# A change to a kernel

A Trainium2 kernel in raw Bass. Each change is traced through the code before it is run; then its result is given, and at the end why.

## The inputs

From the reference program:

~~~python
D_MODEL = 1024
BATCH = 1
SEQ = 512
DEPTH = 1
DEC_BATCH = 8
DEC_SEQ = 8
PAST_LEN = 2048
PAGE_SIZE = 128
SSM_WIDTH = D_MODEL // 2
SSM_GROUP = 16
SSM_GROUPS = SSM_WIDTH // SSM_GROUP
SSM_STATE = 64
DT_MIN = 0.001
DT_MAX = 0.1
SWA_HEADS = 8
SWA_KV_HEADS = 2
SWA_REP = SWA_HEADS // SWA_KV_HEADS
SWA_HEAD_DIM = 64
SWA_WIDTH = SWA_HEADS * SWA_HEAD_DIM
SWA_KV_WIDTH = SWA_KV_HEADS * SWA_HEAD_DIM
WINDOW = 128
REL_BUCKETS = 32
REL_MAX_DIST = 128
MEM_TOKENS = 256
MEM_HEADS = 4
MEM_HEAD_DIM = 128
MEM_WIDTH = MEM_HEADS * MEM_HEAD_DIM
N_BRANCHES = 3
IN_SPLITS = (SSM_WIDTH, SWA_WIDTH, SWA_KV_WIDTH, SWA_KV_WIDTH, MEM_WIDTH)
IN_COLS = sum(IN_SPLITS) + N_BRANCHES * D_MODEL
N_EXPERT_GROUPS = 4
EXPERTS_PER_GROUP = 8
N_EXPERTS = N_EXPERT_GROUPS * EXPERTS_PER_GROUP
TOP_K_IN_GROUP = 2
D_EXPERT = D_MODEL // 4
EPS = 1e-6
NEG_INF = -1e30
kernel_name = 'hybrid_s5_swa_sink_memx_hmoe_step'
~~~

The reference program's inputs, by name, type and shape:

~~~text
x_prompt: float32 [1, 512, 1024]
x_sample: float32 [8, 8, 1024]
cache_swa_k: float32 [1, 8, 128, 2, 64]
cache_swa_v: float32 [1, 8, 128, 2, 64]
state_ssm_re: float32 [1, 8, 32, 64]
state_ssm_im: float32 [1, 8, 32, 64]
cache_mem_k: float32 [1, 8, 256, 4, 128]
cache_mem_v: float32 [1, 8, 256, 4, 128]
mem_prompt: float32 [1, 256, 1024]
norm1_g: float32 [1, 1024]
w_in: float32 [1, 1024, 4864]
lam_re: float32 [1, 32, 64]
lam_im: float32 [1, 32, 64]
log_dt: float32 [1, 32]
bm_re: float32 [1, 32, 64, 16]
bm_im: float32 [1, 32, 64, 16]
cm_re: float32 [1, 32, 16, 64]
cm_im: float32 [1, 32, 16, 64]
d_skip: float32 [1, 512]
w_glu: float32 [1, 512, 512]
b_glu: float32 [1, 512]
sinks: float32 [1, 8]
rel_table: float32 [32, 8]
mem_norm_g: float32 [1, 1024]
w_mem_kv: float32 [1, 1024, 1024]
w_br_ssm: float32 [1, 512, 1024]
w_br_swa: float32 [1, 512, 1024]
w_br_mem: float32 [1, 512, 1024]
w_out: float32 [1, 1024, 1024]
norm2_g: float32 [1, 1024]
w_rg: float32 [1, 1024, 4]
b_rg: float32 [1, 4]
w_rexp: float32 [1, 1024, 32]
b_rexp: float32 [1, 32]
w_e_gate: float32 [1, 32, 1024, 256]
w_e_up: float32 [1, 32, 1024, 256]
w_e_down: float32 [1, 32, 256, 1024]
final_norm_g: float32 [1024]
~~~

## The kernel

This version passes the check below. Parts that the changes do not touch are left out, as marked.

~~~python
from contextlib import ExitStack
# ... lines 2 to 7 stand in the diff
ACT = mybir.ActivationFunctionType
AX = mybir.AxisListType.X
P = 128
D = 1024
KT = D // P
NP_, NB, NQ = 512, 8, 8
T = NP_ + NB * NQ
TT = 5
ROWS = [128, 128, 128, 128, 64]
TH = T // 2
G, CH, ST = 32, 16, 64
L = 8
NC = T // L
# ... lines 21 to 31 left out
WB = 2048
NBLOCKS = 34
RING = 4
# ... lines 35 to 37 left out
O_W = 0
O_X = 8192
O_TH = 12800
O_Z = 17408
O_O = 19712
O_H = O_Z
O_Q = 24320
O_UG = 26624
O_KT = 28928
O_KV = 29504
O_RS, O_EPS, O_KTS = 30784, 30800, 30816
O_ID = 31360
O_ONE = 31488
O_SM = 31616
# ... lines 52 to 58 stand in the diff
S_A8 = 640
S_SC = 768
S_ST = 896
A_VT, A_Y, A_UC, A_TAIL = O_A, O_A + 4096, O_A + 8704, O_A + 12800
A_US = A_TAIL
A_KS = A_TAIL + 2560
A_S = A_TAIL
SLOTS = PC + NB + 1 + NB
A_ZERO = A_TAIL + 5184
A_UP = A_TAIL
A_XR = [O_A + 1024 * t for t in range(4)] + [O_A + 8704]
O_XG, O_DG = O_O, O_UG
A_MK, A_MV = O_A, O_A + 2048
A_MKV, A_KMT, A_SB, A_SKT = O_A + 4096, O_A + 6144, O_A + 7168, O_A + 7444
A_SC, A_PT, A_BI, A_SV, A_SVN = O_A + 8532, O_A + 10580, O_A + 12628, O_A + 14676, O_A + 15700
A_QZ, A_QS, A_SEL = O_A + 16724, O_A + 17748, O_A + 18004
# ... lines 75 to 80 stand in the diff
M_R = O_TH + 2416
M_XG, M_XGT = 22528, 24576
M_THE, M_HID, M_HT, M_YO = 26624, 27136, 27648, 28160
M_IDX = 30208
# ... lines 85 to 94 stand in the diff
        for i in range(first, end + 1):
            chunks += [("gu", i, h, x) for h in range(2) for x in range(2)] if i < end else []
            chunks += [("d", i - 1, 0, x) for x in range(2)] if i > first else []
    return chunks
CHUNKS = plan_chunks()
CHUNK_AT = {name: n for n, name in enumerate(CHUNKS)}
N_MAIN = 6 * NPAIR
# ... lines 102 to 115 left out
assert 10 * OVER <= 40 * TT
assert _at[0] <= O_Z
def plan_jobs():
# ... lines 119 to 122 left out
    jobs += [f"g{j}" for j in range(EARLY)]
    jobs += [f"Z{i}" for i in range(4)] + [f"mm{i}" for i in range(4)] + ["kmT"]
# ... lines 125 to 134 left out
    for t in range(TT - 1):
        jobs += [f"w0{t}"] + ([f"rk{t - 2}"] if t >= 2 else []) + [f"w1{t}"]
        jobs += ([f"x2T{t - 1}"] if t >= 1 else []) + ([f"tb{t - 2}"] if t >= 2 else [])
        jobs += [f"w2{t}"] + ([f"lg{t - 1}"] if t >= 1 else []) + [f"w3{t}"]
    jobs += ["w04", "rk2", "x2T3", "tb2", "w24", "lg3", "x2T4", "lg4", "rk3", "tb3", "rk4", "tb4", "cnt"]
    return {j: i for i, j in enumerate(jobs)}
EARLY = 4
# ... lines 142 to 148 stand in the diff
    return PIECES[first:first + FILL[step]] if step < len(FILL) else PIECES[first:]
def piece_block(piece):
# ... lines 151 to 156 stand in the diff
SAMPLE = [n for n, unit in enumerate(UNITS) if unit[0] in ("ws", "ms")]
SWA = [n for n, unit in enumerate(UNITS) if unit[0] in ("w", "ws")]
J = plan_jobs()
def build(nc, small, ssm, h0, xT, x, memT, mem, wstream, wexp, bias, sbias, skT, sv, mkT, mv, cache_k, cache_v,
          const, rows, wr, out_y, out_kvp, out_mem, out_sk, out_sv, out_ssm):
    u_d = nc.dram_tensor("u_rows", [T, 512], F32)
    k_d = nc.dram_tensor("k_pad", [G, CH, 240], F32)
    kvs_d = nc.dram_tensor("kv_sample", [64, 256], F32)
    x2_d = nc.dram_tensor("xn2_rows", [T, D], F32)
    y_d = nc.dram_tensor("expert_rows", [PAIRS, D], F32)
    def regions(name, dtype):
        tensors = []
        with ExitStack() as stack:
# ... lines 170 to 188 stand in the diff
        ps_ready = sem("ps_ready")
        ps_free = [sem(f"ps_free{i}") for i in range(4)]
        vec_step, act_step = sem("vec_step"), sem("act_step")
        w_ready = [sem(f"w_ready{i}") for i in range(RING)]
# ... lines 193 to 199 stand in the diff
        rs_ready, diag_ready = sem("rs_ready"), sem("diag_ready")
        u_sb, kv_sb, kT_sb, kts_sb, q_sb = (sem(n) for n in ("u_sb", "kv_sb", "kT_sb", "kts_sb", "q_sb"))
        u_out, kvs_out, kz_out = sem("u_out"), sem("kvs_out"), sem("kz_out")
        exp_ssm, trig, ang_ready, par_ready = sem("exp_ssm"), sem("trig"), sem("ang_ready"), sem("par_ready")
        zero_set, y_built, vt_built = sem("zero_set"), sem("y_built"), sem("vt_built")
        ks_sb, vt_sb, ug_sb = sem("ks_sb"), sem("vt_sb"), sem("ug_sb")
        scan, scanned = sem("scan"), sem("scanned")
        yc_sb, gelu_in, gelu_th, zc_ready, z_sb = sem("yc_sb"), sem("gelu_in"), sem("gelu_th"), sem("zc_ready"), sem("z_sb")
        qm_sb, memn, memsq, mkv_sb, kmT_sb, thg_sb, zz_ready = (sem(n) for n in (
            "qm_sb", "memn", "memsq", "mkv_sb", "kmT_sb", "thg_sb", "zz_ready"))
        qz_ready, sel_ready = sem("qz_ready"), sem("sel_ready")
        stat_ready, exp_ready, p_ready, pt_ready, o_sb = (sem(n) for n in (
            "stat_ready", "exp_ready", "p_ready", "pt_ready", "o_sb"))
        ld_kv = [sem(f"ld_kv{i}") for i in range(4)]
        gate_sb, gate_used, h_ready = sem("gate_sb"), sem("gate_used"), sem("h_ready")
        ss2, rt_ready, x2_ready, x2T_sb, gate_d, gate_e, m_onehot, oh_ready, idx_ready = (
# ... lines 216 to 221 stand in the diff
        x2_out = [sem(f"x2_out{i}") for i in range(2)]
        ew_ready = [sem(f"ew_ready{i}") for i in range(NSLOT)]
        ew_used = sem("ew_used")
        xg_ready = [sem(f"xg_ready{i}") for i in range(2)]
        y_sent = [sem(f"y_sent{i}") for i in range(2)]
        xt_ps, xT_sb, gu_ps, th_ready, hid_ready, hT_ps, hT_sb, y_ps, y_copied = (
            sem(n) for n in ("xt_ps", "xT_sb", "gu_ps", "th_ready", "hid_ready", "hT_ps", "hT_sb", "y_ps", "y_copied"))
        ssf, rootf, y_sum, y_done, y_st = (sem(n) for n in ("ssf", "rootf", "y_sum", "y_done", "y_st"))
        out_st = sem("out_st")
        block = ctx.enter_context(nc.Block())
        def pair(job):
            return J[job] % 4
        def filled(eng, job):
            eng.wait_ge(ps_ready, J[job] + 1)
# ... lines 236 to 240 left out
        def gate_slot(j):
            return O_UG + j * T if j < EARLY else O_PW + (j % 3) * T
# ... lines 243 to 257 left out
        @block.sync
        def _(sp):
            sp.dma_start(at(O_SM, (1, N_SMALL)), small).then_inc(ld["small"], 16)
            for s in range(RING):
                sp.dma_start(at(O_W + s * WB, (1, WB)), wstream[s]).then_inc(w_ready[s], 16)
                if s == 0:
                    sp.wait_ge(ld_xT[3], 16)
                if s == 1:
                    for t in range(TT):
                        R = ROWS[t]
                        sp.dma_start(at(A_XR[t], (1, D), pn=R), x[t * 128:t * 128 + R, :]).then_inc(ld_row[t], 16)
                    sp.dma_start(at(A_XR[4], (1, D), p0=64, pn=64), x[512:576, :]).then_inc(ld_row[4], 16)
            with sp.Fori(1, NBLOCKS // RING) as r:
                for s in range(RING):
                    sp.wait_ge(w_used, r * RING + (s + 1 - RING))
                    sp.dma_start(at(O_W + s * WB, (1, WB)), wstream[r * RING + s]).then_inc(w_ready[s], 16)
            for b in range(NBLOCKS // RING * RING, NBLOCKS):
                sp.wait_ge(w_used, b + 1 - RING)
                sp.dma_start(at(O_W + (b % RING) * WB, (1, WB)), wstream[b]).then_inc(w_ready[b % RING], 16)
            def chunk(n, e):
                kind, i, h, x = CHUNKS[n]
                o = 4096 if kind == "d" else 2048 * h
                sp.dma_start(at(SLOTS_E[n % NSLOT], (1, 2048)), wexp[e, :, o:o + 2048]).then_inc(ew_ready[n % NSLOT], 16)
            filled(sp, f"O{len(UNITS) - 1}")
# ... lines 282 to 287 stand in the diff
            for n in range(10, 14):
                sp.wait_ge(w_used, NBLOCKS - 13 + n)
                chunk(n, 2 * CHUNKS[n][1] + CHUNKS[n][3])
            filled(sp, f"lg{TT - 1}")
            sp.wait_ge(x2_out[0], 48)
            sp.wait_ge(x2_out[1], 32)
            for n in range(14, N_MAIN):
                wait_pos(sp, ew_used, n + 1 - NSLOT)
                chunk(n, 2 * CHUNKS[n][1] + CHUNKS[n][3])
            with sp.If(overflow(sp) > 0):
                for n in range(N_MAIN, len(CHUNKS)):
                    j = 2 * (CHUNKS[n][1] - NPAIR) + CHUNKS[n][3]
                    e = sp.value_load(at(M_IDX + 256 + j, (1, 1), pn=1).bitcast(I32), min_val=0, max_val=NE - 1)
                    sp.wait_ge(ew_used, n + 1 - NSLOT)
                    chunk(n, e)
                for s in range(2):
                    sp.wait_ge(y_sent[s], 16 * (NPAIR_ALL // 2))
            for s in range(2):
                sp.wait_ge(y_sent[s], 16 * (NPAIR // 2))
            sp.dma_start(at(M_GF, (1, D)), bass.AP(rows.tensor, rows.offset + D, [[0, P], [1, D]])).then_inc(ld["gf"], 16)
            for t in range(TT):
                R = ROWS[t]
                for k in range(2):
                    sp.dma_start(at(A_WG + t * 2048 + k * D, (1, D), pn=R),
                                 y_d[k * T + t * 128:k * T + t * 128 + R, :]).then_inc(ld_row[t], 16)
            for t in range(TT):
                R = ROWS[t]
                sp.wait_ge(y_done, t + 1)
                sp.dma_start(out_y[t * 128:t * 128 + R, :], at(O_H + t * D, (1, D), pn=R)).then_inc(y_st, 16)
            sp.wait_ge(y_st, 16 * TT)
        @block.tensor
        def _(pe):
            blocks_taken = [0]
            def take(job):
                if J[job] >= 4:
                    pe.wait_ge(ps_free[pair(job)], J[job] // 4)
            def weights():
                b = blocks_taken[0]
                blocks_taken[0] += 1
                pe.wait_ge(w_ready[b % RING], 16 * (b // RING + 1))
                return O_W + (b % RING) * WB
            owed = []
            def signed(ins):
                if owed:
                    ins.then_inc(*owed.pop(0))
# ... lines 333 to 338 stand in the diff
                take(job)
                p = pair(job)
                for half in range(2):
                    for kt in range(kts):
                        if job == "q0" and half == 0:
                            pe.wait_ge(xn_ready, kt + 1)
                        last = mm(pat(p, half * 512, (1, TH)), at(w + kt * wstep, (1, 128)),
                                  at(src + kt * T + half * TH, (1, TH)), start=(kt == 0), stop=(kt == kts - 1))
                return last
            def rows_of(job, off, w, wn, n, src, t, kts=KT, wstep=None, srcw=T):
                wstep = wn if wstep is None else wstep
                R = ROWS[t]
                for kt in range(kts):
                    if job == "u0" and off == 0:
                        pe.wait_ge(gx_ready, kt + 1)
                    last = mm(pat(pair(job), off, (1, n), pn=R), at(src + kt * srcw + t * 128, (1, R)),
                              at(w + kt * wstep, (1, n)), start=(kt == 0), stop=(kt == kts - 1))
                return last
            def side_by_side(job, src, ws):
                for kt in range(KT):
                    for i, (w, n) in enumerate(ws):
                        last = mm(pat(pair(job), 0, (1, n), p0=64 * i, pn=64), at(src + kt * T + 512, (1, 64)),
                                  at(w + kt * 256, (1, n)), start=(kt == 0), stop=(kt == KT - 1))
# ... lines 362 to 370 left out
            for t in range(2, TT - 1):
                take(f"u{t}")
# ... lines 373 to 375 left out
            take("u4")
# ... lines 377 to 379 left out
            take("rsb")
            for t in range(TT):
                R = ROWS[t]
                last = mm(pat(pair("rsb"), t * 128, (1, R)), at(O_ONE, (1, 128), pn=R), at(O_DG + t * 128, (1, R), pn=R),
# ... lines 384 to 386 left out
            for t in range(TT - 1):
                take(f"kv{t}")
                rows_of(f"kv{t}", 0, w, 256, 256, O_XG, t).then_inc(ps_ready, 1)
            take("kv4")
# ... lines 391 to 394 left out
            take("kT")
# ... lines 396 to 399 left out
            for m in range(4):
                if m % 2 == 0:
                    w = weights()
                columns(f"q{m}", w + (m % 2) * 128, 256, O_X, KT).then_inc(ps_ready, 1)
# ... lines 404 to 406 left out
            for i in range(8):
                take(f"K{i}")
                for n in range(4):
                    g = 4 * i + n
                    last = mm(pat(pair(f"K{i}"), n * 128, (1, 128), pn=CH), at(O_TH + 2048 + g * CH, (1, CH)),
# ... lines 412 to 414 left out
            for i in range(4):
                take(f"VT{i}")
                for n in range(8):
                    last = turn_tile(pat(pair(f"VT{i}"), n * 128, (1, 128)),
                                               at(O_O + (8 * i + n) * 128, (1, 128)), ident)
                last.then_inc(ps_ready, 1)
            for i in range(4):
                pe.wait_ge(up_sb, i + 1)
                take(f"U{i}")
# ... lines 424 to 437 left out
            for d in range(8):
                if d % 2 == 0:
                    w = weights()
                columns(f"g0{d}", w + (d % 2) * 128, 256, O_X, KT).then_inc(ps_ready, 1)
                if d % 2:
                    owed.append((w_used, 1))
            for m in range(4):
                if m % 2 == 0:
                    w = weights()
                columns(f"qm{m}", w + (m % 2) * 128, 256, O_X, KT).then_inc(ps_ready, 1)
# ... lines 448 to 451 left out
            for i in range(4):
                take(f"Y{i}")
                for n in range(8):
                    g = 8 * i + n
                    dst = pat(pair(f"Y{i}"), n * 128, (1, 128), pn=NC)
# ... lines 457 to 459 left out
            for j in range(EARLY):
                if j % 2 == 0:
                    w = weights()
                columns(f"g{j}", w + (j % 2) * 128, 256, O_X, KT).then_inc(ps_ready, 1)
# ... lines 464 to 489 left out
            for m in range(4):
                columns(f"G{m}", w + m * 128, 512, O_Z, 4).then_inc(ps_ready, 1)
            owed.append((w_used, 1))
            def scores(n):
# ... lines 494 to 516 left out
                else:
                    pe.wait_ge(qz_ready, 2)
                    for b4 in range(4):
                        pe.wait_ge(ld_kv[b4], 16 * (2 * a + 1))
                    for h in range(MH):
                        for b4 in range(4):
                            last = mm(pat(p, 0, (1, MEM), p0=32 * b4, pn=32), at(A_QZ + (4 * a + b4) * 128 + h * 32, (1, 32)),
                                      at(A_MK + b4 * 1024 + h * MEM, (1, MEM)), start=(h == 0), stop=(h == MH - 1))
                last.then_inc(ps_ready, 1)
            def turn(n):
                kind, a, b = UNITS[n]
                pe.wait_ge(p_ready, n + 1)
                take(f"T{n}")
# ... lines 530 to 536 left out
                elif kind == "ws":
# ... lines 538 to 545 left out
            def outputs(n):
                kind, a, b = UNITS[n]
                pe.wait_ge(pt_ready, n + 1)
                take(f"O{n}")
                p = pair(f"O{n}")
                pt = A_PT + (n % 2) * 1024
                if kind == "w":
                    kbs = 2 if a else 1
                    for kb in range(kbs):
                        for side in range(2):
                            last = mm(pat(p, 0, (1, 256), p0=64 * side, pn=64),
                                      at(O_KV + (a - (kbs - 1) + kb) * 256 + 128 + 64 * b, (1, 64)),
                                      at(pt + kb * 512 + side * 256, (1, 256)), start=(kb == 0), stop=(kb == kbs - 1))
                elif kind == "m":
                    for h in range(MH):
                        for kb in range(2):
                            last = mm(pat(p, h * 128, (1, 128)), at(A_MKV + kb * 1024 + 512 + h * 128, (1, 128)),
                                      at(pt + kb * 512 + h * 128, (1, 128)), start=(kb == 0), stop=(kb == 1))
                elif kind == "ws":
                    pe.wait_ge(ld["svn"], 16)
                    pe.wait_ge(svn_ready, 16)
                    for kv in range(2):
                        for hf in range(2):
                            for b4 in range(4):
                                bb, row = 4 * hf + b4, (kv * 2 + hf) * 128 + b4 * 32
                                dst = pat(p, hf * 128 + kv * 64, (1, 64), p0=32 * b4, pn=32)
                                mm(dst, at(pt + row, (1, 32)), at(A_SV + bb * 128 + kv * 64, (1, 64)), start=True, stop=False)
                            for b4 in range(4):
                                bb, row = 4 * hf + b4, (kv * 2 + hf) * 128 + b4 * 32
                                dst = pat(p, hf * 128 + kv * 64, (1, 64), p0=32 * b4, pn=32)
                                last = mm(dst, at(pt + 512 + row, (1, 32), pn=8),
                                          at(A_SVN + bb * 128 + kv * 64, (1, 64), pn=8), start=False, stop=True)
                else:
                    for b4 in range(4):
                        pe.wait_ge(ld_kv[b4], 16 * (2 * a + 2))
                    for kb in range(2):
                        for b4 in range(4):
                            last = mm(pat(p, 0, (1, 512), p0=32 * b4, pn=32), at(pt + kb * 128 + b4 * 32, (1, 32)),
                                      at(A_MK + b4 * 1024 + kb * 512, (1, 512)), start=(kb == 0), stop=(kb == 1))
                last.then_inc(ps_ready, 1)
            def rotate(n):
                pe.wait_ge(sel_ready, SAMPLE.index(n) + 1)
                take(f"R{n}")
# ... lines 589 to 594 left out
            pe.wait_ge(qm_sb, 4)
            pe.wait_ge(kmT_sb, 1)
            pe.wait_ge(mkv_sb, 4)
            n_units = len(UNITS)
            held, pieces_left = {}, list(PIECES)
            def piece(name):
                kind, n, blk = name[0], int(name[1:].rstrip("ab")), piece_block(name)
# ... lines 602 to 622 stand in the diff
                for b in list(held):
                    if any(piece_block(q) == b for q in pieces_left):
                        break
                    del held[b]
                    done += 1
                if done:
                    owed.append((w_used, done))
            scores(0)
            for n in range(n_units + 1):
                if n + 1 < n_units:
# ... lines 633 to 637 left out
                for q in pieces_at(n):
                    piece(q)
                if n < n_units:
                    turn(n)
            for q in pieces_at(n_units + 1):
                piece(q)
            pe.wait_ge(gate_used, 16)
            def turn_norm(t):
                R = ROWS[t]
                pe.wait_ge(h_ready, 4 * (t + 1))
                take(f"x2T{t}")
                for kt in range(KT):
                    last = turn_tile(pat(pair(f"x2T{t}"), kt * 128, (1, R)),
                                     at(O_H + t * D + kt * 128, (1, 128), pn=R), at(O_ID, (1, R), pn=R))
                last.then_inc(ps_ready, 1)
            def logits(t):
# ... lines 654 to 657 left out
                take(f"lg{t}")
                for kt in range(KT):
                    last = mm(pat(pair(f"lg{t}"), 0, (1, 40), pn=R), at(M_X2T + (t % 2) * 1024 + kt * 128, (1, R)),
                              at(M_WR + kt * 40, (1, 40)), start=(kt == 0), stop=(kt == KT - 1))
                last.then_inc(ps_ready, 1)
            def ranks(t):
                R = ROWS[t]
                pe.wait_ge(m_onehot, t + 1)
                take(f"rk{t}")
                dst = pat(pair(f"rk{t}"), 0, (1, 32), pn=R)
                last = mm(dst, at(R_TRI, (1, R), pn=R), at(R_M + t * 32, (1, 32), pn=R), start=True, stop=(t == 0))
                if t:
                    last = mm(dst, at(O_ONE, (1, R)), at(R_MC + (t - 1) * 32, (1, 32)), start=False, stop=True)
                last.then_inc(ps_ready, 1)
            def table(t):
                R = ROWS[t]
                pe.wait_ge(oh_ready, t + 1)
                take(f"tb{t}")
                for x in range(2):
                    for k in range(2):
                        last = mm(pat(pair(f"tb{t}"), 0, (1, 2 * NPAIR), p0=RB * x, pn=RB),
# ... lines 679 to 683 left out
            for t in range(TT - 1):
                for b in range(4):
                    if t == 0:
                        w_out[b] = weights()
                    take(f"w{b}{t}")
# ... lines 689 to 697 left out
            for b in (0, 2):
                take(f"w{b}4")
# ... lines 700 to 788 left out
        def _(act):
            c = Chain(act, act_step)
            fn = nc.scalar.activation
            for i in range(4):
                act.dma_start(at(O_XG + i * 2 * T, (1, 2 * T)), xT[:, i * 2 * T:(i + 1) * 2 * T]).then_inc(ld_xT[i], 16)
            act.dma_start(at(O_TH, (1, 2048)), ssm).then_inc(ld["ssm"], 16)
            act.dma_start(at(O_ID, (1, 128)), const[:, 0:128]).then_inc(ld["const"], 16)
            act.wait_ge(ld["small"], 16)
            fn(at(O_SM + S_T, (1, 32)), at(O_SM + S_LD, (1, 32)), ACT.Exp).then_inc(exp_ssm, 1)
            act.wait_ge(ang_ready, 1)
            fn(at(O_SM + S_T + 32, (1, 32)), at(O_SM + S_T + 64, (1, 32)), ACT.Exp).then_inc(exp_ssm, 1)
            fn(at(O_SM + S_T + 96, (1, 64)), at(O_SM + S_T + 160, (1, 64)), ACT.Sin).then_inc(trig, 1)
            act.wait_ge(ones_set, 2)
            for t in range(TT):
# ... lines 803 to 805 left out
                fn(at(A_Y, (1, D)), at(A_XR[t], (1, D)), ACT.Square, accum_out=at(O_RS + t, (1, 1))).then_inc(x_sq, 1)
            act.wait_ge(x_sq, TT)
            fn(at(O_RS, (1, TT)), at(O_RS, (1, TT)), ACT.Sqrt, scale=1.0 / D, bias=at(O_EPS, (1, 1))).then_inc(root_ready, 1)
# ... lines 809 to 868 left out
            act.sem_inc(gate_sb, EARLY)
# ... lines 870 to 881 left out
            for t in range(2):
                wait_pos(act, memsq, t)
                fn(at(A_MKV, (1, D)), at(A_MV + t * D, (1, D)), ACT.Square, accum_out=at(O_RS + 8 + t, (1, 1))).then_inc(memsq, 1)
            act.wait_ge(memsq, 2)
            fn(at(O_RS + 8, (1, 2)), at(O_RS + 8, (1, 2)), ACT.Sqrt, scale=1.0 / D, bias=at(O_EPS, (1, 1))).then_inc(root_ready, 1)
            act.wait_ge(rs_ready, 2)
            for i in range(4):
                filled(act, f"mm{i}")
                c.do(fn(at(A_MKV + i * 256, (1, 256)), pat(pair(f"mm{i}"), 0, (1, 256)), ACT.Copy, scale=at(O_RS + 8, (1, 1))))
                copy_out(f"mm{i}", at(A_MKV + 1024 + i * 256, (1, 256)), pat(pair(f"mm{i}"), 512, (1, 256)), mkv_sb,
# ... lines 892 to 894 left out
            for m in range(4):
                filled(act, f"G{m}")
                c.free(fn(at(A_THG + m * T, (TH, 2), (1, TH)), pat(pair(f"G{m}"), 0, (512, 2), (1, TH)), ACT.Tanh, scale=0.5,
                          bias=at(O_SM + S_BG + m, (1, 1))), f"G{m}")
            act.wait_ge(*c.last)
            act.sem_inc(thg_sb, 1)
            def stat(n, k):
                return O_SM + S_ST + (n % 2) * 28 + 4 * k
            def exponentials(n):
# ... lines 904 to 908 left out
                if kind in ("w", "ws"):
                    keys = 136 if kind == "ws" else (256 if a else 128)
                    for m in range(4):
                        fn(at(sc + m * 256, (1, keys)), at(sc + m * 256, (1, keys)), ACT.Exp,
                           bias=at(stat(n, 1) + m, (1, 1)), accum_out=at(stat(n, 3) + m, (1, 1)))
                    fn(at(stat(n, 4), (1, 4)), at(stat(n, 2), (1, 4)), ACT.Exp).then_inc(exp_ready, 1)
                else:
                    for m in range(4 if kind == "m" else 1):
                        ins = fn(at(sc + m * 256, (1, 256)), pat(pair(f"S{n}"), m * 256, (1, 256)), ACT.Exp, scale=MEM_SCALE,
# ... lines 918 to 921 left out
            def turned(n):
# ... lines 923 to 927 left out
                if kind == "ws":
                    c.do(fn(at(pt, (1, 512)), pat(p, 0, (1, 512)), ACT.Copy))
                    ins = fn(at(pt + 512, (1, 512), pn=8), pat(p, 512, (1, 512), pn=8), ACT.Copy)
                else:
                    w = 256 if kind == "ms" else (512 if kind == "w" and a == 0 else 1024)
                    ins = fn(at(pt, (1, w)), pat(p, 0, (1, w)), ACT.Copy)
# ... lines 934 to 936 left out
            def output(n):
# ... lines 938 to 940 left out
                if kind == "w":
                    ins = fn(at(O_O + 2 * b * T + a * 128, (T, 2), (1, 128)), pat(p, 0, (128, 2), (1, 128)), ACT.Copy)
                elif kind == "m":
                    ins = fn(at(O_O + 2304 + a * 128, (T, 4), (1, 128)), pat(p, 0, (128, 4), (1, 128)), ACT.Copy)
                c.free(ins, f"O{n}")
                act.wait_ge(*c.last)
                act.sem_inc(o_sb, 1)
            def rotated(n):
                kind, a, b = UNITS[n]
                if kind == "ms":
                    copy_out(f"R{n}", at(O_O + 2304 + 512 + a * 32, (NQ, 4), (T, 4), (1, NQ)),
                             pat(pair(f"R{n}"), 0, (32, 4), (8, 4), (1, NQ)), o_sb)
                    return
                filled(act, f"R{n}")
                for kv in range(2):
                    for side in range(2):
                        ins = fn(at(O_O + 2 * kv * T + 512, (NQ, NB), (T, 2), (1, NQ), p0=64 * side, pn=64),
                                 pat(pair(f"R{n}"), 8 * side, (32, NB), (16, 2), (1, NQ), p0=64 * kv, pn=64), ACT.Copy)
# ... lines 959 to 962 left out
                act.sem_inc(o_sb, 1)
            def gate_half(name):
                j, half = int(name[1:-1]), "ab".index(name[-1])
                filled(act, name)
                if j >= EARLY + 3:
                    act.wait_ge(gate_used, j - 2)
                c.free(fn(at(gate_slot(j) + half * TH, (1, TH)), pat(pair(name), 0, (1, TH)), ACT.Tanh, scale=0.5), name)
# ... lines 970 to 975 stand in the diff
                if n + 1 < n_units:
                    exponentials(n + 1)
                if n - 2 in SAMPLE:
# ... lines 979 to 987 stand in the diff
                R = ROWS[t]
                if t >= 2:
                    filled(act, f"lg{t - 2}")
                copy_out(f"x2T{t}", at(M_X2T + (t % 2) * 1024, (128, KT), (1, R)),
                         pat(pair(f"x2T{t}"), 0, (128, KT), (1, R)), x2T_sb)
            def shift(b):
                filled(act, f"w{b}4")
                fn(at(M_THE + b * 128, (1, 256), pn=64), pat(pair(f"w{b}4"), 0, (1, 256), p0=64, pn=64), ACT.Copy)\
                    .then_inc(side_ready, 1)
            for t in range(TT):
# ... lines 998 to 1007 left out
                fn(at(M_JUNK, (1, D), pn=R), at(O_H + t * D, (1, D), pn=R), ACT.Square, accum_out=ss).then_inc(ss2, 1)
                act.wait_ge(ss2, t + 1)
                fn(ss, ss, ACT.Sqrt, scale=1.0 / D, bias=at(O_EPS, (1, 1), pn=R)).then_inc(rt_ready, 1)
# ... lines 1011 to 1013 left out
            fn(last, last, ACT.Copy, scale=at(R_SS + 4, (1, 1), pn=ROWS[4])).then_inc(x2_ready, 1)
            act.wait_ge(gate_d, 1)
            fn(at(R_GE, (1, 20)), at(R_GE, (1, 20)), ACT.Exp).then_inc(gate_e, 1)
            fn(at(R_ED, (1, 5)), at(R_ED, (1, 5)), ACT.Exp).then_inc(gate_e, 1)
            def rows_turned(i):
                act.wait_ge(xt_ps, i + 1)
                wait_pos(act, gu_ps, i - 1)
                fn(at(M_XGT + (i % 2) * 1024, (1, 1024)), pat(0, 0, (1, 1024)), ACT.Copy).then_inc(xT_sb, 1)
            def hidden_turned(i):
                act.wait_ge(hT_ps, i + 1)
                wait_pos(act, y_ps, i - 1)
                fn(at(M_HT + (i % 2) * 256, (1, 256)), pat(2, 0, (1, 256)), ACT.Copy).then_inc(hT_sb, 1)
            def gate(i):
                act.wait_ge(gu_ps, i + 1)
                wait_pos(act, hid_ready, i - 1)
                fn(at(M_THE + (i % 2) * 256, (1, 256)), pat(1, (i % 2) * 512, (1, 256)), ACT.Tanh, scale=0.5)\
# ... lines 1030 to 1042 left out
            fn(at(R_SS + 15, (1, 1)), at(O_EPS, (1, 1)), ACT.Sqrt)
            for t in range(TT):
# ... lines 1045 to 1047 left out
                fn(at(M_JUNK, (1, D), pn=R), at(O_H + t * D, (1, D), pn=R), ACT.Square, accum_out=ss).then_inc(ssf, 1)
                act.wait_ge(ssf, t + 1)
                fn(ss, ss, ACT.Sqrt, scale=1.0 / D, bias=at(O_EPS, (1, 1), pn=R)).then_inc(rootf, 1)
        @block.vector
        def _(dve):
            c = Chain(dve, vec_step)
            v = nc.vector
            def sm(k, n=32, p0=0, pn=P):
                return at(O_SM + S_T + 32 * k, (1, n), p0=p0, pn=pn)
# ... lines 1057 to 1066 left out
            for kt in range(KT):
                if kt % 2 == 0:
                    dve.wait_ge(ld_xT[kt // 2], 16)
                c.do(v.tensor_scalar(at(O_XG + kt * T, (1, T)), at(O_XG + kt * T, (1, T)), at(O_SM + S_G1 + kt, (1, 1)), None,
                                     ALU.mult), gx_ready)
            op(v.tensor_scalar(at(O_SM + S_BG, (1, 4)), at(O_SM + S_BG, (1, 4)), 0.5, None, ALU.mult))
# ... lines 1073 to 1157 left out
            for hf in range(2):
                dims = ((144, 16), (CH, 9), (1, CH))
                g0 = 16 * hf
                dst = at(A_Y + g0 * 144, *dims)
# ... lines 1162 to 1234 left out
            def advance(src, dst, k):
                v.tensor_tensor(at(t1, (64, 2), (32, 2), (1, G)), at(O_SM + S_A8, (64, 2), (32, 2), (1, G)),
                                at(A_S + src, (0, 2), (CS, 2), (1, G)), ALU.mult).then_inc(scan, 1)
# ... lines 1238 to 1249 left out
            for n in range(NB):
                src, dst = (64 + n) * G, (73 + n) * G
# ... lines 1252 to 1270 left out
            dve.wait_ge(out_st, 16 * 2)
# ... lines 1272 to 1287 left out
            def maxima(n):
# ... lines 1289 to 1293 left out
                if kind in ("w", "ws"):
# ... lines 1295 to 1302 left out
                    else:
                        keys = 136
                        sc_v = at(sc, (256, 4), (1, keys))
                        sink = at(O_SM + S_SS, (1, 2), (0, 2))
# ... lines 1307 to 1318 left out
                    c.do(v.tensor_tensor(stat(n, 2), sink, stat(n, 0), ALU.subtract), stat_ready)
# ... lines 1320 to 1323 left out
            def divide(n):
                kind, a, b = UNITS[n]
                if kind in ("w", "ws"):
                    dve.wait_ge(exp_ready, SWA.index(n) + 1)
# ... lines 1328 to 1335 left out
                elif kind == "ms":
                    op(v.reciprocal(stat(n, 5, 1), stat(n, 3, 1)))
                    c.do(v.tensor_scalar(stat(n, 6), at(A_SB + 272, (1, 4)), stat(n, 5, 1), None, ALU.mult), p_ready)
                else:
                    keys = 256 if kind == "m" or a else 128
                    op(v.reciprocal(stat(n, 5), stat(n, 3)))
                    c.do(v.tensor_tensor(at(sc, (256, 4), (1, keys)), at(sc, (256, 4), (1, keys)),
                                         at(O_SM + S_ST + (n % 2) * 28 + 20, (1, 4), (0, keys)), ALU.mult), p_ready)
            def select(n):
                k, job, base = SAMPLE.index(n), f"O{n}", O_SM + S_ST + (n % 2) * 28
# ... lines 1346 to 1364 left out
            for kv in range(2):
                for side in range(2):
                    op(v.tensor_copy(at(A_QS + 8 * side, (32, NB), (16, 2), (1, NQ), p0=64 * kv, pn=64),
                                     at(O_Q + 2 * kv * T + 512, (NQ, NB), (T, 2), (1, NQ), p0=64 * side, pn=64)), False)
# ... lines 1369 to 1371 left out
            def piece(name):
# ... lines 1373 to 1375 left out
                m0 = at(O_TH + d * T, (1, T))
                gate = O_TH + d * T if kind == "c" else gate_slot(n)
                if kind == "p":
                    dve.wait_ge(gate_sb, n + 1)
                g2 = at(gate, (TH, 2), (1, TH))
                c.free(v.scalar_tensor_tensor(g2, g2, 1.0, pat(pair(name), 0, (512, 2), (1, TH)), ALU.add, ALU.mult), name)
                if kind == "p":
                    c.settle()
                    if n < 8:
# ... lines 1385 to 1390 stand in the diff
                if n + 1 < n_units:
                    maxima(n + 1)
                if n < n_units:
# ... lines 1394 to 1408 stand in the diff
                c.settle()
                dve.sem_inc(h_ready, 1)
            def add_sides(b):
# ... lines 1412 to 1418 stand in the diff
                c.free(v.scalar_tensor_tensor(h[1], at(M_THE + b * 128, (1, 256), pn=64), 0.5, h[1], ALU.mult, ALU.add), job)
                c.settle()
                dve.sem_inc(h_ready, 2)
            def inverse_norm(t):
                ss = at(R_SS + t, (1, 1), pn=ROWS[t])
                dve.wait_ge(rt_ready, t + 1)
                c.do(v.reciprocal(ss, ss), rs_last if t == TT - 1 else None)
                c.settle()
            def norm(t):
                if t == 0:
# ... lines 1429 to 1431 left out
                    c.do(v.tensor_tensor(at(M_WR, (40, KT), (1, 40)), at(M_WR, (40, KT), (1, 40)), at(M_GT, (1, KT), (0, 40)),
# ... lines 1433 to 1436 left out
                c.do(v.scalar_tensor_tensor(at(M_X2 + (t % 2) * 1024, (1, D)), at(O_H + t * D, (1, D)), at(R_SS + t, (1, 1)),
# ... lines 1438 to 1477 left out
            def add_table(t):
# ... lines 1479 to 1482 left out
                elif t < TT - 1:
# ... lines 1484 to 1488 left out
            def numbers(src, col, n):
                f, z = at(src, (1, n)), at(R_TB + 32, (1, n))
# ... lines 1491 to 1585 left out
            def combine(t):
                R = ROWS[t]
                h = at(O_H + t * D, (1, D), pn=R)
# ... lines 1589 to 1592 left out
            def finish(t):
                R = ROWS[t]
                h = at(O_H + t * D, (1, D), pn=R)
# ... lines 1596 to 1606 left out
        @block.gpsimd
        def _(pool):
            stores = [0]
            def store(dst, src):
                pool.dma_start(dst, src).then_inc(out_st, 16)
# ... lines 1612 to 1631 left out
            for s in range(L):
                pool.dma_start(at(A_VT, (128, G), (1, 128), p0=CH * s, pn=CH),
# ... lines 1634 to 1638 left out
            pool.dma_start(at(A_MK, (1, KT * MEM)), memT).then_inc(ld["memT"], 16)
# ... lines 1640 to 1656 left out
            pool.wait_ge(mkv_sb, 4)
            store(out_mem.rearrange("(t p) f -> p t f", p=128), at(A_MKV, (1024, 2), (1, 1024)))
            for a in range(2):
                for part, src in enumerate((mkT, mv)):
                    if part or a:
                        filled(pool, f"{'S' if part else 'O'}{UNITS.index(('ms', a if part else a - 1, 0))}")
                    for b4 in range(4):
# ... lines 1664 to 1671 stand in the diff
            pool.dma_start(at(R_TRI, (1, N_CONST - 128)), const[:, 128:N_CONST]).then_inc(ld["rows"], 16)
            for t in range(TT):
                R = ROWS[t]
                if t == TT - 1:
                    filled(pool, f"w2{t}")
                    nc.gpsimd.memset(at(M_XG, (1, 2048)), 0.0).then_inc(xg_clear, 1)
                if t == TT - 1:
# ... lines 1679 to 1681 left out
                    nc.gpsimd.tensor_tensor(at(M_X2, (1, D), pn=R), at(O_H + t * D, (1, D), pn=R), at(M_G2, (1, D), pn=R),
# ... lines 1683 to 1716 left out
            pool.wait_ge(out_st, 16 * stores[0])
# ... lines 1718 to 1720 left out
def kernel(**inputs):
# ... lines 1722 to 1730 left out
    small = cat([
        dup(a["lam_re"][0]), dup(a["lam_im"][0]), tile(a["log_dt"][0], (P, 1)),
        a["norm1_g"][0].reshape(KT, P).T, a["mem_norm_g"][0].reshape(KT, P).T, a["b_glu"][0].reshape(4, P).T,
# ... lines 1734 to 1741 left out
    xT = x.reshape(T, KT, P).transpose(2, 1, 0).reshape(P, -1)
    memT = a["mem_prompt"][0].reshape(MEM, KT, P).transpose(2, 1, 0).reshape(P, -1)
    w_in, w_kv = a["w_in"][0], a["w_mem_kv"][0]
    at = np.cumsum([0, 512, 512, 256, 512])
# ... lines 1746 to 1753 left out
    blocks += gate_blocks[:EARLY // 2]
# ... lines 1755 to 1759 left out
    for kind, i in BRANCH_BLOCKS:
# ... lines 1761 to 1810 left out
~~~

## The check

Each version is built for the chip and then run in the instruction-level simulator with its race detector on. The run must end, and the outputs must be finite and agree with the reference within bounds. A version can fail by a data race, a semaphore race, a deadlock, NaN or inf, wrong values, a read of memory that it has not written, or a refusal by the build. The simulator fills memory that was never written with NaN and refuses most reads of bytes that still belong to an earlier tile. The race detector takes semaphore waits and drains, with what follows from them, as order. Queue order serves between TensorE's matmuls and transposes, except in the row-tile case below; on another engine it does not order a compute instruction's write after an earlier compute instruction's read, whatever the distance. It also counts as data races, when nothing orders them, two engines on one PSUM bank and 32-partition quadrant, reads included; two matmuls from different row tiles of one tiling mode into one bank and quadrant; and two Pool instructions in which different Q7 cores both read or both write the same 16 partitions, the cores being counted from each operand's start partition. A wait on an engine's compute instruction covers its earlier compute instructions. Most reads of SBUF or PSUM bytes last written under another tensor's name are refused, padding included.

## Change 1, to the kernel above

~~~diff
--- before.py
+++ after.py
@@ -2,6 +2,7 @@
 import concourse.bass as bass
 from concourse import mybir
 F32 = mybir.dt.float32
+F32R = mybir.dt.float32r
 U32 = mybir.dt.uint32
 I32 = mybir.dt.int32
 ALU = mybir.AluOpType
@@ -52,7 +53,7 @@
 O_PW = 32640
 O_A = 34368
 WORDS = 53136
-REGIONS = [(0, O_TH), (O_TH, O_A), (O_A, WORDS)]
+REGIONS = [(0, O_TH), (O_TH, O_Z), (O_Z, O_A), (O_A, WORDS)]
 S_LR, S_LI, S_LD, S_G1, S_GM, S_BG, S_DS, S_SK, S_SS = 0, 32, 64, 96, 104, 112, 116, 148, 156
 N_SMALL = 158
 S_T = 160
@@ -75,6 +76,10 @@
 A_THG = O_A + 8704
 O_QM = O_O + 2304
 A_WG = O_A
+A_XH, A_OSH, A_OMH = O_A + 12628, O_Z, O_A + 10324
+HI_AT = {("p", 0): O_A, ("p", 1): O_A + 2048, ("g", 3): O_UG, ("g", 4): O_A, ("g", 5): O_UG,
+         ("p", 2): O_A + 4096, ("g", 6): O_A, ("g", 7): O_A + 2048, ("p", 3): O_A + 6144}
+SPLITS = ["os", ("p", 0), "x0", "x1", ("p", 1), ("g", 3), ("g", 4), ("g", 5), "om", ("p", 2), ("g", 6), ("g", 7), ("p", 3)]
 M_X2 = O_X
 M_X2T = O_X + 2048
 M_G2, M_WR, M_BR, M_GT = O_TH, O_TH + 2048, O_TH + 2368, O_TH + 2408
@@ -85,10 +90,10 @@
 M_JUNK = O_KT
 M_GF = M_XG
 A_GL = A_TAIL
-SLOTS_E = [O_A + 2048 * j for j in range(9)] + [O_SM] + [O_W + 2048 * j for j in (2, 3, 0, 1)]
+SLOTS_E = [O_A + 2048 * j for j in (4, 2, 0, 1, 7, 8, 3, 5, 6)] + [O_SM] + [O_W + 2048 * j for j in (2, 3, 0, 1)]
 SLOTS_E += [O_X, O_X + 2048, O_TH]
 NSLOT = len(SLOTS_E)
-assert SLOTS_E[8] + 2048 <= WORDS and O_X + 4096 <= O_TH
+assert max(SLOTS_E[:9]) + 2048 <= WORDS and O_X + 4096 <= O_TH
 def plan_chunks():
     chunks = []
     for first, end in ((0, NPAIR), (NPAIR, NPAIR_ALL)):
@@ -142,7 +147,8 @@
 PIECES = [f"c{d}" for d in range(8)] + [f"g{j}{h}" for j in range(EARLY, EARLY + 3) for h in "ab"]
 PIECES += [f"p{j}" for j in range(EARLY)]
 for _j in range(EARLY, 16):
-    PIECES += [f"p{_j}"] + ([f"g{_j + 3}a", f"g{_j + 3}b"] if _j + 3 < 16 else [])
+    PIECES += [f"p{_j}"] + (["p5"] if _j == 4 else []) + ([f"g{_j + 3}a", f"g{_j + 3}b"] if _j + 3 < 16 else [])
+PIECES.pop(len(PIECES) - 1 - PIECES[::-1].index("p5"))
 FILL = [1, 1, 1, 1, 1, 1, 1, 1, 1, 1, 2, 2, 4, 4, 4, 4]
 def pieces_at(step):
     first = sum(FILL[:step])
@@ -151,6 +157,12 @@
     kind, n = piece[0], int(piece[1:].rstrip("ab"))
     return kind, n // (2 if kind == "g" else 4)
 BRANCH_BLOCKS = list(dict.fromkeys(piece_block(q) for q in PIECES))
+def block_index(block):
+    return NBLOCKS - 4 - len(BRANCH_BLOCKS) + BRANCH_BLOCKS.index(block)
+def last_piece(block):
+    return [q for q in PIECES if piece_block(q) == block][-1]
+def is_late(piece):
+    return piece[0] == "p" or (piece[0] == "g" and int(piece[1:-1]) >= EARLY + 3)
 UNITS = [("w", qt, kv) for qt in range(2) for kv in range(2)] + [("ms", 0, 0)]
 UNITS += [("w", qt, kv) for qt in range(2, 4) for kv in range(2)] + [("ws", 0, 0), ("ms", 1, 0)]
 UNITS += [("m", qt, 0) for qt in range(4)]
@@ -170,19 +182,21 @@
             for i, (start, end) in enumerate(REGIONS):
                 tensors.append(stack.enter_context(nc.sbuf_tensor(f"{name}{i}", [P, end - start], dtype)))
         return tensors
-    sb = regions("sb", F32)
+    sb, sr = regions("sb", F32), regions("sr", F32R)
     with ExitStack() as ctx:
         def sem(name):
             return ctx.enter_context(nc.semaphore(name))
         ps = [ctx.enter_context(nc.psum_tensor(f"ps{i}", [P, 1024], F32)) for i in range(4)]
         def view(tensors, off, dims, p0=0, pn=P):
-            i = next(i for i, (_, end) in enumerate(REGIONS) if off < end) if isinstance(off, int) else 2
+            i = next(i for i, (_, end) in enumerate(REGIONS) if off < end) if isinstance(off, int) else 3
             start, end = REGIONS[i]
             if isinstance(off, int):
                 assert off + sum(s * (n - 1) for s, n in dims if s > 0) < end
             return bass.AP(tensors[i], (off - start) + p0 * (end - start), [[end - start, pn]] + [[s, n] for s, n in dims])
         def at(off, *dims, p0=0, pn=P):
             return view(sb, off, dims, p0, pn)
+        def r32(off, n):
+            return view(sr, off, ((1, n),))
         def pat(i, off, *dims, p0=0, pn=P):
             return bass.AP(ps[i], p0 * 1024 + off, [[1024, pn]] + [[s, n] for s, n in dims])
         ident = at(O_ID, (1, 128))
@@ -193,7 +207,7 @@
         w_used = sem("w_used")
         ld = {n: sem("ld_" + n) for n in ("small", "ssm", "const", "h0", "memT", "mem", "bias", "samp", "svn", "uc", "T",
                                           "rows", "wr", "gf")}
-        ld_x = [sem(f"ld_x{t}") for t in range(TT)]
+        ld_x4 = sem("ld_x4")
         ld_xT = [sem(f"ld_xT{i}") for i in range(4)]
         ld_row = [sem(f"ld_row{t}") for t in range(TT)]
         x_sq, ones_set, gx_ready, xn_ready = sem("x_sq"), sem("ones_set"), sem("gx_ready"), sem("xn_ready")
@@ -216,6 +230,7 @@
             sem(n) for n in ("ss2", "rt_ready", "x2_ready", "x2T_sb", "gate_d", "gate_e", "m_onehot", "oh_ready", "idx_ready"))
         oh2_ready, tb2_ps, over_step, side_ready, wr_ready, rs_last, x2_gain = (
             sem(n) for n in ("oh2_ready", "tb2_ps", "over_step", "side_ready", "wr_ready", "rs_last", "x2_gain"))
+        hi_ready, lo_ready = sem("hi_ready"), sem("lo_ready")
         xg_clear = sem("xg_clear")
         t_ready, svn_ready, up_sb, root_ready = sem("t_ready"), sem("svn_ready"), sem("up_sb"), sem("root_ready")
         k_out = [sem(f"k_out{i}") for i in range(4)]
@@ -282,6 +297,10 @@
             sp.wait_ge(out_st, 16 * 7)
             sp.wait_ge(o_sb, len(UNITS))
             for n in range(9):
+                if n == 1:
+                    filled(sp, "g15b")
+                if n == 6:
+                    filled(sp, "p15")
                 chunk(n, 2 * CHUNKS[n][1] + CHUNKS[n][3])
             sp.wait_ge(gate_used, 16)
             chunk(9, 2 * CHUNKS[9][1] + CHUNKS[9][3])
@@ -333,6 +352,10 @@
                 return ins
             def mm(*a, **kw):
                 return signed(nc.tensor.matmul(*a, **kw))
+            def three(out, w_hi, w_lo, x_hi, x_lo, start, stop):
+                mm(out, r32(w_hi, 128), r32(x_hi, TH), start=start, stop=False)
+                mm(out, r32(w_hi, 128), r32(x_lo, TH), start=False, stop=False)
+                return mm(out, r32(w_lo, 128), r32(x_hi, TH), start=False, stop=stop)
             def turn_tile(*a):
                 return signed(nc.tensor.transpose(*a))
             def columns(job, w, wstep, src, kts):
@@ -602,21 +625,36 @@
                 if blk not in held:
                     held[blk] = weights()
                 w = held[blk]
+                if is_late(name):
+                    pe.wait_ge(lo_ready, SPLITS.index(blk) + 1)
+                    wh = HI_AT[blk]
                 if kind == "g":
                     half = "ab".index(name[-1])
+                    if name == "g7a":
+                        pe.wait_ge(lo_ready, SPLITS.index("x1") + 1)
                     take(name)
                     for kt in range(KT):
-                        last = mm(pat(pair(name), 0, (1, TH)), at(w + (n % 2) * 128 + kt * 256, (1, 128)),
-                                  at(O_X + kt * T + half * TH, (1, TH)), start=(kt == 0), stop=(kt == KT - 1))
-                else:
-                    src = {"c": O_Z, "p": O_O + n // 8 * 2304}[kind]
+                        wo, xo = (n % 2) * 128 + kt * 256, kt * T + half * TH
+                        if is_late(name):
+                            last = three(pat(pair(name), 0, (1, TH)), wh + wo, w + wo, A_XH + xo, O_X + xo, kt == 0, kt == KT - 1)
+                        else:
+                            last = mm(pat(pair(name), 0, (1, TH)), at(w + wo, (1, 128)), at(O_X + xo, (1, TH)),
+                                      start=(kt == 0), stop=(kt == KT - 1))
+                elif kind == "c":
                     if name == "c0":
                         pe.wait_ge(zz_ready, 1)
+                    last = columns(name, w + (n % 4) * 512, 128, O_Z, 4)
+                else:
                     if name == "p0":
-                        pe.wait_ge(o_sb, 10)
+                        pe.wait_ge(lo_ready, SPLITS.index("os") + 1)
                     if name == "p8":
-                        pe.wait_ge(o_sb, n_units)
-                    last = columns(name, w + (n % 4) * 512, 128, src, 4)
+                        pe.wait_ge(lo_ready, SPLITS.index("om") + 1)
+                    take(name)
+                    for half in range(2):
+                        for kt in range(4):
+                            wo, xo = (n % 4) * 512 + kt * 128, kt * T + half * TH
+                            last = three(pat(pair(name), half * 512, (1, TH)), wh + wo, w + wo,
+                                         (A_OSH if n < 8 else A_OMH) + xo, O_O + n // 8 * 2304 + xo, kt == 0, kt == 3)
                 last.then_inc(ps_ready, 1)
                 pieces_left.pop(0)
                 done = 0
@@ -970,6 +1008,12 @@
                 if half:
                     act.wait_ge(*c.last)
                     act.sem_inc(gate_sb, 1)
+            def high_weights(block):
+                b = block_index(block)
+                act.wait_ge(w_ready[b % RING], 16 * (b // RING + 1))
+                fn(r32(HI_AT[block], 2048), at(O_W + (b % RING) * WB, (1, WB)), ACT.Copy).then_inc(hi_ready, 1)
+            def high(dst, src, n):
+                fn(r32(dst, n), at(src, (1, n)), ACT.Copy).then_inc(hi_ready, 1)
             n_units = len(UNITS)
             exponentials(0)
             for n in range(n_units + 2):
@@ -979,9 +1023,39 @@
                     rotated(n - 2)
                 if 1 <= n <= n_units and n - 1 not in SAMPLE:
                     output(n - 1)
+                if n == 11:
+                    act.wait_ge(o_sb, 11)
+                    filled(act, "O10")
+                    high(A_OSH, O_O, 2304)
+                    high_weights(("p", 0))
+                if n == 12:
+                    high(A_XH, O_X, 2304)
+                    high(A_XH + 2304, O_X + 2304, 2304)
+                    high_weights(("p", 1))
+                if n == 13:
+                    act.wait_ge(gate_used, 4)
+                    high_weights(("g", 3))
+                    filled(act, last_piece(("p", 0)))
+                    high_weights(("g", 4))
+                if n == 15:
+                    act.wait_ge(o_sb, n_units)
+                    high(A_OMH, O_O + 2304, 2304)
+                    act.wait_ge(out_st, 16 * 7)
+                    high_weights(("p", 2))
                 for q in pieces_at(n):
                     if q[0] == "g":
                         gate_half(q)
+                    if q == "g8b":
+                        filled(act, last_piece(("g", 3)))
+                        high_weights(("g", 5))
+                    if q == "g10b":
+                        filled(act, last_piece(("g", 4)))
+                        high_weights(("g", 6))
+                    if q == "g11b":
+                        filled(act, last_piece(("p", 1)))
+                        high_weights(("g", 7))
+                    if q == "g12b":
+                        high_weights(("p", 3))
                 if n < n_units:
                     turned(n)
             def copy_x2T(t):
@@ -1385,6 +1459,12 @@
                         c.do(v.scalar_tensor_tensor(m0, m0, 0.5, at(gate, (1, T)), ALU.mult, ALU.add), gate_used)
                     else:
                         c.do(v.tensor_tensor(at(O_Q + d * T, (1, T)), m0, at(gate, (1, T)), ALU.add), gate_used)
+            def low(what, src, hi, n):
+                k = SPLITS.index(what) + 1
+                dve.wait_ge(hi_ready, k)
+                v.tensor_tensor(r32(src, n), at(src, (1, n)), at(hi, (1, n)), ALU.subtract).then_inc(lo_ready, 1)
+            def low_weights(block):
+                low(block, O_W + (block_index(block) % RING) * WB, HI_AT[block], WB)
             n_units = len(UNITS)
             maxima(0)
             for n in range(n_units + 2):
@@ -1394,15 +1474,40 @@
                     divide(n)
                 if n - 1 in SAMPLE:
                     select(n - 1)
+                if n == 11:
+                    low("os", O_O, A_OSH, 2304)
+                    low_weights(("p", 0))
+                if n == 15:
+                    low("om", O_O + 2304, A_OMH, 2304)
+                    low_weights(("p", 2))
                 for q in pieces_at(n):
                     if q[0] != "g":
                         piece(q)
+                    if q == "p0":
+                        filled(dve, "g6b")
+                        low("x0", O_X, A_XH, 2304)
+                    if q == "p1":
+                        low("x1", O_X + 2304, A_XH + 2304, 2304)
+                    if q == "p2":
+                        low_weights(("p", 1))
+                    if q == "p4":
+                        low_weights(("g", 3))
+                    if q == "p5":
+                        low_weights(("g", 4))
+                    if q == "p6":
+                        low_weights(("g", 5))
+                    if q == "p8":
+                        low_weights(("g", 6))
+                    if q == "p9":
+                        low_weights(("g", 7))
+                    if q == "p10":
+                        low_weights(("p", 3))
             c.settle()
             n5 = TT
             def add_h(b, t):
                 R, job = ROWS[t], f"w{b}{t}"
                 if b == 0:
-                    dve.wait_ge(ld_x[t], 16)
+                    dve.wait_ge(ld_kv[t], 16 * 5)
                 filled(dve, job)
                 h = at(O_H + t * D + b * 256, (1, 256), pn=R)
                 c.free(v.scalar_tensor_tensor(h, pat(pair(job), 0, (1, 256), pn=R), 0.5, h, ALU.mult, ALU.add), job)
@@ -1412,7 +1517,7 @@
                 job = f"w{b}4"
                 h = [at(O_H + 4 * D + (b + i) * 256, (1, 256), pn=64) for i in range(2)]
                 if b == 0:
-                    dve.wait_ge(ld_x[4], 16)
+                    dve.wait_ge(ld_x4, 16)
                 filled(dve, job)
                 op(v.scalar_tensor_tensor(h[0], pat(pair(job), 0, (1, 256), pn=64), 0.5, h[0], ALU.mult, ALU.add), False)
                 dve.wait_ge(side_ready, b // 2 + 1)
@@ -1664,8 +1769,9 @@
                         pool.dma_start(at(A_MK + b4 * 1024, (1, 1024)), src[4 * a + b4]).then_inc(ld_kv[b4], 16)
             for t in range(TT):
                 R = ROWS[t]
-                filled(pool, ("c7", "c7", "p7", "p7", "p15")[t])
-                pool.dma_start(at(O_H + t * D, (1, D), pn=R), x[t * 128:t * 128 + R, :]).then_inc(ld_x[t], 16)
+                filled(pool, ("p7", "p7", "p7", "p7", "p15")[t])
+                pool.dma_start(at(O_H + t * D, (1, D), pn=R), x[t * 128:t * 128 + R, :])\
+                    .then_inc(ld_kv[t] if t < TT - 1 else ld_x4, 16)
             pool.wait_ge(gate_used, 16)
             pool.dma_start(at(M_G2, (1, D)), bass.AP(rows.tensor, rows.offset, [[0, P], [1, D]])).then_inc(ld["rows"], 16)
             pool.dma_start(at(M_WR, (1, 368)), wr).then_inc(ld["wr"], 16)
~~~

### Trace

1. The hunks in order.
- F32R is added.
- REGIONS splits into four; the SBUF tensors are sb0..3 plus same-address sr0..3.
- A_XH (O_A+12628), A_OSH (O_Z), A_OMH (O_A+10324), HI_AT and SPLITS are added.
- SLOTS_E is permuted.
- PIECES moves p5 before g7a.
- Helpers block_index, last_piece and is_late are added.
- `view` uses region 3, and `r32` is added.
- ld_x becomes ld_x4 (t=4) plus ld_kv (t=0..3); hi_ready and lo_ready are added.
- SP: waits on g15b and p15 inside the first nine chunks.
- PE: late g and all p pieces use three F32R matmuls, gated by lo_ready.
- ACT: high parts are written at n = 11, 12, 13, 15 and after g8b, g10b, g11b, g12b.
- DVE: low parts are written in place; add_h waits 16*5 on ld_kv.
- Pool: the x reloads wait for p7 or p15.

2. Piece schedule. FILL gives one piece in each of steps 0..9: c0..c7, g4a, g4b. Step 10 has g5a, g5b; step 11 g6a, g6b; step 12 p0..p3; step 13 p4, p5, g7a, g7b; step 14 g8a, g8b, p6, g9a; step 15 g9b, p7, g10a, g10b; the rest come at step 16. The `PIECES.pop` index finds the last "p5", so exactly one remains.

3. Do the producer orders match SPLITS? ACT issues os, p0-block, x0, x1, p1-block, g3, g4, then g5 after g8b (step 14), om and p2-block (n=15), g6 after g10b, g7 after g11b, p3-block after g12b. That is SPLITS order. DVE issues os, p0 (n=11), x0 after piece p0, x1 after p1, p1-block after p2, g3 after p4, g4 after p5, g5 after p6, om and p2-block at n=15, then g6, g7, p3. The indices agree, so the counts close.

4. Does a high copy overwrite live data? A_XH spans O_A+12628..17236: A_BI, A_SV, A_SVN and the first 512 words of A_QZ, which only unit ms0 reads. The last reader of A_SV and A_SVN is O9, covered by `filled(act, "O10")`. A_OMH spans 10324..12628, the end of A_SC and all of A_PT, and is written after O14 is evacuated. The p0 and p1 block copies lie over A_MK, last read by O10. The p2 block copy lies over A_MKV and waits for `out_st` 16*7 and all outputs. The g3 copy lies over the early gate slots and waits `gate_used` 4, which p0..p3 supply at DVE step 12. The g5 copy waits for g7b, and the g4 copy for p3. These placements close.

5. Expert slots: chunk 0 goes to O_A+8192..10240, below A_OMH. Chunk 1 (O_A+4096), chunks 2 and 3 (O_A, O_A+2048) and chunks 4 and 5 (over A_XH) follow g15b. Chunk 6 (O_A+6144), chunk 7 (O_A+14336 is chunk 4; chunk 7 is O_A+10240) and chunk 8 follow p15. By g15b, pieces p8..p11, the readers of the p2 block copy, are done. Closed.

6. Reloads of x: O_H tile 0 is 17408..18432, tile 1 reaches 19456 (both inside A_OSH), tiles 2 and 3 reach into O_O, and p7 is the last SSM/SWA projection. Tile 4 (21504..22528) touches the memory half and waits for p15. ld_kv[b4] receives two values of a times two parts, 64, and then the x load makes 80 = 16*5. PE's largest wait is 64, met before the reload. Closed.

7. Names: `low` writes O_X, O_O and the weight slots under sr. Late g and p pieces read them through r32. The early readers g4..g6 use sb, and x0 comes only after `filled(dve, "g6b")`. Weight slots are refilled by DMA under sb. The matmul operands in `three` are both F32R, and the output of 288 columns fits a bank. No fault is seen.

8. Now the waits ACT places on its own counter. At n == 11: `act.wait_ge(o_sb, 11)`, then `filled(act, "O10")`, then `high(A_OSH, O_O, 2304)`. How many o_sb increments exist by then? UNITS: 0..3 w, 4 ms, 5..8 w, 9 ws, 10 ms, 11..14 m; SAMPLE = [4, 9, 10].

9. Count in ACT's own order. `output(n - 1)` runs for non-sample units and `rotated(n - 2)` for samples; each ends in one increment (`act.sem_inc(o_sb, 1)`, or `copy_out(..., o_sb)`).
- n=1..4: units 0..3, total 4.
- n=5: unit 4 is a sample, nothing.
- n=6: rotated(4) and output(5), total 6.
- n=7, 8, 9: units 6, 7, 8, total 9.
- n=10: n-1=9 is a sample and n-2=8 is not, nothing.
- n=11: rotated(9), total 10; n-1=10 is a sample, so no output.
- The wait then asks for 11.

10. Who could supply the eleventh? rotated(10) is ACT's work at n=12, behind the wait on the same in-order engine; output(11) is also at n=12. Could copy_out add more than one? The memory key/value copies are four copy_out calls against `pe.wait_ge(mkv_sb, 4)`, one each. Could another engine add to o_sb, or the ws branch add twice? The body of select, copy_out and four lines of rotated are left out. The removed `pe.wait_ge(o_sb, 10)` before p0, though, needed exactly units 0..9 (the SWA half), and SP's full wait is `len(UNITS)` = 15. One increment per unit satisfies both: 10 through the ws unit, 15 in all. An extra increment would make the old p0 wait come true before the ws rotation had landed. The number 10 is therefore what ACT can reach here.

11. Consequence: ACT stops at n=11 with o_sb = 10. hi_ready stays 0, so DVE stops in `low("os", ...)` at `dve.wait_ge(hi_ready, 1)`. PE's p0 needs lo_ready 2, and PE also runs out of probabilities and freed PSUM pairs. SP waits for o_sb 15. No engine outside the loop can raise o_sb. By contrast the wait at n == 15, `o_sb, n_units`, does close: n=12 adds rotated(10) and output(11), n=13..15 add units 12..14, total 15.

12. Weighing: placement, names, split order, slots and reload counts all close as far as the printed lines show. The wait for 11 at n == 11 is met on every schedule, before any high part is written, and its only source lies behind it in ACT's own stream. The forecast is a hang in the simulator, with left-out increments of o_sb as the only doubt.

Verdict before the run: it deadlocks (chance of passing: 5 in 100).

### Result

The version deadlocked.

~~~text
DeadlockException: Deadlock detected!
simulate(): machine quiescent with 7 timeline(s) still parked — deadlock:
  Core 0: ACT waits for an instruction of its own.
  The program has branches, so an instruction said to be still to come may never run.
  Core 0: ACT is stuck at I-5742 (EventSemaphore, just before kernel.py:1016): o_sb (Sem180) is 10 and must be >= 11. ACT I-5766 (EventSemaphore, just before kernel.py:982) would add 1, but comes 15 instructions after this wait, on the same engine; 4 more instructions would add to it.
  Core 0: PL is stuck at I-7700 (DMACopy, kernel.py:1773): ps_ready (Sem100) is 122 and must be >= 145. PE I-2713 (Matmult, kernel.py:354) would add 1, but comes 8 instructions after I-2705, where PE is stuck; 81 more instructions would add to it.
  Core 0: SP is stuck at I-7978 (FusedRegOps, just before kernel.py:288): w_used (Sem111) is 21 and must be >= 22. PE I-2956 (Matmult, kernel.py:360) would add 2, but comes 235 instructions after I-2705, where PE is stuck; 7 more instructions would add to it.
  Core 0: DVE is stuck at I-6874 (TensorTensor, kernel.py:1465): hi_ready (Sem204) is 0 and must be >= 1. ACT I-5743 (Activation, kernel.py:1016) would add 1, but comes 1 instruction after I-5742, where ACT is stuck; 12 more instructions would add to it.
  Core 0: PE is stuck at I-2705 (EventSemaphore, just before kernel.py:354): pt_ready (Sem179) is 11 and must be >= 12. ACT I-5756 (EventSemaphore, just before kernel.py:955) would add 1, but comes 8 instructions after I-5742, where ACT is stuck; 3 more instructions would add to it.
~~~

## Why change 1 failed

Another version passed the same check. Against the failing version:

~~~diff
--- before.py
+++ after.py
@@ -1024,7 +1024,7 @@
                 if 1 <= n <= n_units and n - 1 not in SAMPLE:
                     output(n - 1)
                 if n == 11:
-                    act.wait_ge(o_sb, 11)
+                    act.wait_ge(o_sb, 10)
                     filled(act, "O10")
                     high(A_OSH, O_O, 2304)
                     high_weights(("p", 0))
@@ -1462,7 +1462,7 @@
             def low(what, src, hi, n):
                 k = SPLITS.index(what) + 1
                 dve.wait_ge(hi_ready, k)
-                v.tensor_tensor(r32(src, n), at(src, (1, n)), at(hi, (1, n)), ALU.subtract).then_inc(lo_ready, 1)
+                v.tensor_tensor(r32(src, n), at(src, (1, n)), r32(hi, n).bitcast(F32), ALU.subtract).then_inc(lo_ready, 1)
             def low_weights(block):
                 low(block, O_W + (block_index(block) % RING) * WB, HI_AT[block], WB)
             n_units = len(UNITS)
~~~

At n == 11 ACT meets `act.wait_ge(o_sb, 11)`. One increment belongs to each unit, in ACT's order: `output(n - 1)` for non-samples, `rotated(n - 2)` for the samples 4, 9 and 10. By n=11 units 0..8 and `rotated(9)` have given 10. `rotated(10)` and `output(11)` run at n=12, behind the wait on ACT itself. The message agrees: o_sb is 10, I-5766 would add 1, and 4 more would add to it, 15 in all.

The others follow. `hi_ready` stays 0, so DVE stops at I-6874 in `low("os", ...)`. PE stops at I-2705 because `pt_ready` is 11, and its next increment is ACT's I-5756. SP waits for `w_used` 22, Pool for `ps_ready` 145.

The repaired wait asks for 10. That cures the fault: `high(A_OSH, O_O, 2304)` reads only `O_O` up to `O_O + 2304`, while unit 10 writes from `O_O + 2304` on, so units 0..9 suffice. The old PE wait before p0 also asked for 10.

The deciding rule comes from the code and the message: a wait cannot be met by an increment that lies behind it in the same instruction stream. A chip would hang too, by the code; not run there.

The trace in hindsight. The forecast was right. Step 9 decided it, and its total of 10 is the message's value. Step 10 inferred one increment per unit from partly unprinted bodies; the message's 10 plus five settles that.

Step 7, "No fault is seen", is false, and step 12's claim that names close falls with it. ACT writes the high parts through `r32` (sr), but `low` reads them with `at(hi, (1, n))` (sb), a read the check refuses. The deadlock came first, so this run did not reach it.

Step 11, "SP waits for o_sb 15", is false: SP is stuck earlier, on `w_used`, 21 against 22. PE waits for `pt_ready` 12 in `outputs(11)`, before it reaches p0.

To carry over. When a wait is added inside a software-pipelined loop on the engine that also increments that semaphore, count the increments ahead of it in that engine's own stream, with the one-step-later units counted where they are really issued.
